# A change to a kernel

A Trainium2 kernel in raw Bass. Each change is traced through the code before it is run; then its result is given, and at the end why.

## The inputs

From the reference program:

~~~python
D_MODEL = 1024
BATCH = 1
SEQ = 256
DEPTH = 4
CHUNK = 64
Q_BLOCK = 128
N_MIXERS = 3
RMS_EPS = 1e-6
NEG_INF = -1e30
SB_HEADS = 16
SB_HEAD_DIM = 64
MLA_HEADS = 16
MLA_NOPE = 64
MLA_ROPE = 32
MLA_V = 64
MLA_Q_RANK = 384
MLA_KV_RANK = 256
ROPE_THETA = 10000.0
SWA_Q_HEADS = 16
SWA_KV_HEADS = 4
SWA_HEAD_DIM = 64
SWA_WINDOW = 128
SWA_WINDOW_CHUNKS = SWA_WINDOW // CHUNK
SWA_KEYS = SWA_WINDOW_CHUNKS * CHUNK
REL_BUCKETS = 32
REL_MAX_DIST = 128
FFN_HIDDEN = -(-8 * D_MODEL // (3 * 256)) * 256
N_SB = (DEPTH + 2) // 3
N_MLA = (DEPTH + 1) // 3
N_SWA = DEPTH // 3
kernel_name = 'interleaved_stickbreak_mla_swa_sink_trunk'
_drawn_inputs = setup_inputs
def setup_inputs(seed: int = 0) -> dict:
    key = jax.random.key(seed)
    ks = iter(jax.random.split(key, 32))
    def w(shape, fan_in):
        return jax.random.normal(next(ks), shape, jnp.float32) * fan_in ** -0.5
    def gain(shape):
        return 1.0 + 0.02 * jax.random.normal(next(ks), shape, jnp.float32)
    def small(shape, s=0.02):
        return s * jax.random.normal(next(ks), shape, jnp.float32)
    D = D_MODEL
    swa_qkv_w = (SWA_Q_HEADS + 2 * SWA_KV_HEADS) * SWA_HEAD_DIM
    return {
        'x': jax.random.normal(next(ks), (BATCH, SEQ, D), jnp.float32),
        'attn_norm': gain((DEPTH, D)),
        'ffn_norm': gain((DEPTH, D)),
        'final_norm': gain((D,)),
        'rel_bias': small((REL_BUCKETS, SWA_Q_HEADS), 0.5),
        'sb_w_qkv': w((N_SB, D, 3 * SB_HEADS * SB_HEAD_DIM), D),
        'sb_w_o': w((N_SB, SB_HEADS * SB_HEAD_DIM, D), SB_HEADS * SB_HEAD_DIM),
        'mla_w_down': w((N_MLA, D, MLA_Q_RANK + MLA_KV_RANK + MLA_ROPE), D),
        'mla_q_norm': gain((N_MLA, MLA_Q_RANK)),
        'mla_kv_norm': gain((N_MLA, MLA_KV_RANK)),
        'mla_w_uq': w((N_MLA, MLA_Q_RANK, MLA_HEADS * (MLA_NOPE + MLA_ROPE)), MLA_Q_RANK),
        'mla_w_ukv': w((N_MLA, MLA_KV_RANK, MLA_HEADS * (MLA_NOPE + MLA_V)), MLA_KV_RANK),
        'mla_w_o': w((N_MLA, MLA_HEADS * MLA_V, D), MLA_HEADS * MLA_V),
        'swa_w_qkv': w((N_SWA, D, swa_qkv_w), D),
        'swa_b_qkv': small((N_SWA, swa_qkv_w)),
        'swa_sinks': small((N_SWA, SWA_Q_HEADS), 0.5),
        'swa_w_o': w((N_SWA, SWA_Q_HEADS * SWA_HEAD_DIM, D), SWA_Q_HEADS * SWA_HEAD_DIM),
        'swa_b_o': small((N_SWA, D)),
        'ffn_w_gate': w((DEPTH, D, FFN_HIDDEN), D),
        'ffn_w_up': w((DEPTH, D, FFN_HIDDEN), D),
        'ffn_w_down': w((DEPTH, FFN_HIDDEN, D), FFN_HIDDEN),
    }
def setup_inputs(seed=0):
    import zlib
    import numpy as np
    out = dict(_drawn_inputs(seed))
    spreads = {}
    factors = {'final_norm': 9.047,
     'mla_q_norm': 8.0,
     'mla_kv_norm': 8.0,
     'swa_b_qkv': 21.956,
     'swa_sinks': 64.0,
     'swa_b_o': 22.312,
     'rel_bias': 6.766}
    for name, (base, spread) in spreads.items():
        noise = np.random.default_rng([zlib.crc32(name.encode()), seed]).standard_normal(out[name].shape)
        drawn = base * np.exp(spread * noise) if base else spread * noise
        out[name] = __import__('jax').numpy.asarray(drawn.astype(out[name].dtype))
    for name, factor in factors.items():
        out[name] = (out[name] * factor).astype(out[name].dtype)
    return out
~~~

## The kernel

This version passes the check below. Parts that the changes do not touch are left out, as marked.

~~~python
import math
from collections import namedtuple
from contextlib import ExitStack
import numpy as np
import concourse.bass as bass
from concourse import mybir
FP32 = mybir.dt.float32
FP32R = mybir.dt.float32r
BF16 = mybir.dt.bfloat16
ALU = mybir.AluOpType
ACT = mybir.ActivationFunctionType
AX_X = mybir.AxisListType.X
P = 128
D = 1024
SEQ = 256
DEPTH = 4
CHUNK = 64
HEADS = 16
HD = 64
KT = D // P
# ... lines 21 to 23 left out
FFN_T = FFN // P
# ... lines 25 to 50 left out
FFN_BASE = [MIXER_BASE[i] + MIXER_UNITS[i] for i in range(DEPTH)]
# ... lines 52 to 54 left out
PIECES = [(u, c * UNIT // n, (c + 1) * UNIT // n) for u, n in enumerate((4, 4, 2)) for c in range(n)]
# ... lines 56 to 58 left out
C_IDENT, C_NEGTRI, C_NEGONE, C_ONE, C_KSUM = (i * P for i in range(5))
# ... lines 60 to 67 left out
MASKS = C_WIDTH - C_TABLE
G_NORM = 0
G_CQ = G_NORM + 8 * NORMS
G_BQK = G_CQ + 6
G_BO = G_BQK + 10
G_SINK = G_BO + 8
G_WIDTH = G_SINK + GROUPS
def trunk(nc, w, x_in, consts, gains, bv, rel_rows, rel_scratch, out):
    ctx = ExitStack()
    with ctx:
        def sb(name, shape, dt=FP32):
            return ctx.enter_context(nc.sbuf_tensor(name, shape, dt))
        def sem(name):
            return ctx.enter_context(nc.semaphore(name))
        raw = [sb(f"raw{i}", [P, UNIT]) for i in range(RAW_SLOTS)]
        w_hi = [sb(f"w_hi{i}", [P, UNIT], FP32R) for i in range(SPLIT_SLOTS)]
        w_lo = [sb(f"w_lo{i}", [P, UNIT], FP32R) for i in range(SPLIT_SLOTS)]
        x = sb("x", [P, KT, SEQ])
        x_split = sb("x_split", [P, KT, 2, SEQ], FP32R)
        x_hi, x_lo = x_split[:, :, 0, :], x_split[:, :, 1, :]
        shared = -(-nc.sbuf_base // 32) * 32
        sb("shared", [P, SHARED // 4])
        def placed(name, shape, dt, at):
            return nc.alloc_sbuf_tensor_at(name, shape, dt, offset=shared + at)
# ... lines 92 to 103 stand in the diff
        bv_rows = sb("bv_rows", [P, 256])
        rel_bias = sb("rel_bias", [P, GROUPS, P])
        rel_lut = sb("rel_lut", [16, 192])
        rel_in = sb("rel_in", [REL_BUCKETS, 16])
        ident_b = sb("ident_b", [P, P], BF16)
        mask_b = sb("mask_b", [P, MASKS], BF16)
        sq = sb("sq", [P, SEQ])
        sq_sum = sb("sq_sum", [P, SEQ])
        ss = sb("ss", [P, 2, SEQ])
        RW = 514
        ms = sb("ms", [P, RW])
        guess = sb("guess", [P, RW])
        rstd = sb("rstd", [P, RW])
        rstd_c = sb("rstd_c", [P, RW])
# ... lines 118 to 126 stand in the diff
        lat = v_all[:, 0:2, :].rearrange("p a n -> p (a n)")[:, 0:6 * SEQ].rearrange("p (k s) -> p k s", s=SEQ)
        lat_hi, lat_lo = o_hi, o_lo
        def pair(b):
            return bank[b][:, :].rearrange("p (a s) -> p a s", a=2)
        def buf(i, n):
            return scratch[:, i * n:(i + 1) * n]
        def both(t):
            return t.unsqueeze(1).to_broadcast([P, 2, SEQ])
        def out_pair(j):
            return x[:, 2 * j:2 * j + 2, :]
        last_squares = scratch[:, 5 * 512:5 * 512 + SEQ]
        def own(h):
# ... lines 139 to 149 stand in the diff
        def gain(n, k):
            return vec[:, G_NORM + 8 * n + k:G_NORM + 8 * n + k + 1]
        raw_loaded = [sem(f"raw_loaded{i}") for i in range(RAW_SLOTS)]
        hi_done = sem("hi_done")
        lo_done = sem("lo_done")
        unit_used = sem("unit_used")
        act_step = sem("act_step")
# ... lines 157 to 169 left out
        neg_tri_done = sem("neg_tri_done")
        cast_done = sem("cast_done")
# ... lines 172 to 177 left out
        out_ready = sem("out_ready")
        out_stored = sem("out_stored")
        def signals(tag, names):
            return namedtuple(f"Signals_{tag}", names)(*(sem(f"{n}_{tag}") for n in names.split()))
# ... lines 182 to 193 stand in the diff
            return w_hi[slot][:, t * n:(t + 1) * n], w_lo[slot][:, t * n:(t + 1) * n]
        block = ctx.enter_context(nc.Block())
        @block.sync
        def _(sp):
            def piece(i):
                u, first, last = PIECES[i]
                sp.dma_start(raw[u][:, first:last], w[u, :, first:last]).then_inc(piece_loaded[i], 16)
            sp.dma_start(x[:, 0:4, :], x_in[:, 0:4, :]).then_inc(x_loaded[0], 16)
            for i in range(4):
                piece(i)
            sp.dma_start(x[:, 4:8, :], x_in[:, 4:8, :]).then_inc(x_loaded[1], 16)
            for i in range(4, 8):
                piece(i)
            sp.dma_start(table[:, 0:C_KSUM], consts[:, 0:C_KSUM]).then_inc(one_loaded, 16)
            for i in range(8, 10):
                piece(i)
            with sp.Fori(0, UNITS // RAW_SLOTS - 1) as turn:
                for s in range(RAW_SLOTS):
                    sp.wait_ge(lo_done, turn * RAW_SLOTS + (s + 1))
                    sp.dma_start(raw[s][:, :], w[turn * RAW_SLOTS + (RAW_SLOTS + s), :, :]).then_inc(raw_loaded[s], 16)
            for j in range(PAIRS):
                sp.wait_ge(out_ready, j + 1)
                sp.dma_start(out[:, 2 * j:2 * j + 2, :], out_pair(j)).then_inc(out_stored, 16)
            sp.wait_ge(out_stored, 16 * PAIRS)
        @block.gpsimd
        def _(pool):
            steps = [0]
            def step(ins):
                steps[0] += 1
                ins.then_inc(pool_step, 1)
                pool.wait_ge(pool_step, steps[0])
            def masks():
                pool.wait_ge(one_loaded, 16)
                pool.tensor_copy(ident_b[:, :], ident).then_inc(cast_done, 1)
                pool.wait_ge(masks_loaded, 16)
                pool.tensor_copy(mask_b[:, :], scratch[:, 0:MASKS]).then_inc(cast_done, 1)
            def model_squares(n):
                tiles = KT if n < NORMS - 1 else KT - 1
                for k in range(tiles):
                    if n == 0:
                        pool.wait_ge(x_loaded[k // 4], 16)
                    elif n < NORMS - 1:
                        pool.wait_ge(norm.lo, 8 * n + k + 1)
                    else:
                        pool.wait_ge(norm.x_new, 8 * (n - 1) + k + 1)
                    dst = sq_sum if k == 0 else sq
                    step(pool.tensor_tensor(dst[:, :], x[:, k, :], x[:, k, :], ALU.mult))
                    if k == tiles - 1:
                        pool.tensor_tensor(ss[:, 0, :], sq_sum[:, :], sq[:, :], ALU.add).then_inc(norm.ss, 1)
# ... lines 243 to 247 left out
            def ffn_products(i):
                f, past = ffn, FFN_CHUNKS * i
                def hidden(c):
                    pool.wait_ge(f.silu, past + c + 1)
                    pool.wait_ge(f.u_new, past + c + 1)
                    pool.tensor_tensor(buf(3, 512), buf(2, 512), buf(1, 512), ALU.mult).then_inc(f.hid, 1)
# ... lines 254 to 257 left out
            def latent_squares():
                c = latent
                m = mixer[1]
                pool.wait_ge(norm.rstd, 2 + 1)
                pool.tensor_tensor(rope_k[:, :], rstd[:, 0:SEQ], table[:, C_KROPE:C_KROPE + SEQ],
                                   ALU.mult).then_inc(m.rope_tab, 1)
                for count, (half, tiles) in enumerate(((1, range(KV_TILE, KV_TILE + KVR_T)),
                                                       (0, range(Q_TILE, Q_TILE + QR_T)))):
                    for k in tiles:
                        pool.wait_ge(c.c_new, k // 2 + 1)
                        dst = sq_sum if k == tiles[0] else sq
                        step(pool.tensor_tensor(dst[:, 0:SEQ], lat[:, k, :], lat[:, k, :], ALU.mult))
                        if k == tiles[-1]:
                            pool.tensor_tensor(ss[:, half, :], sq_sum[:, 0:SEQ], sq[:, 0:SEQ],
                                               ALU.add).then_inc(c.ss, 1)
                            pool.wait_ge(c.ss, count + 1)
                        elif k > tiles[0]:
                            step(pool.tensor_tensor(sq_sum[:, 0:SEQ], sq_sum[:, 0:SEQ], sq[:, 0:SEQ], ALU.add))
            def mla_products():
                m = mixer[1]
                for h in range(HEADS):
                    pool.wait_ge(m.inv_new, h + 1)
                    pr, s = buf(h % 4, 384), small[:, h % 4, :]
# ... lines 281 to 298 stand in the diff
                    pool.wait_ge(m.r_new, g + 1)
                    pr = buf(g % 4, 512).rearrange("p (c s) -> p c s", c=4)
                    r = small[:, g % 4, 12:16].unsqueeze(2).to_broadcast([P, 4, P])
                    pool.tensor_tensor(pr, pr, r, ALU.mult).then_inc(m.p_new, 1)
            def relative_bias():
                pool.wait_ge(lut_copied, 1)
                rows = rel_lut[:, :].unsqueeze(1).to_broadcast([16, CHUNK, 192])
                pool.dma_start(rel_scratch, rows).then_inc(lut_stored, 16)
# ... lines 307 to 309 left out
                                  [[191, CHUNK], [2 * CHUNK * 192, GROUPS], [1, P]])
                    pool.dma_start(rel_bias[HD * a:HD * a + HD, :, :], src).then_inc(rel_loaded, 16)
            for i in range(DEPTH):
                model_squares(2 * i)
# ... lines 314 to 321 stand in the diff
                    latent_squares()
                    mla_products()
                elif i == 2:
                    swa_products()
# ... lines 326 to 329 left out
        def _(act):
            steps = [0]
            def step(ins):
                steps[0] += 1
                ins.then_inc(act_step, 1)
                return steps[0]
            def split(u):
                if u >= UNITS:
                    return
                slot = u % RAW_SLOTS
                act.wait_ge(raw_loaded[slot], 16 * (u // RAW_SLOTS))
                act.wait_ge(unit_used, u - SPLIT_SLOTS + 1)
                act.activation(w_hi[slot][:, :], raw[slot][:, :], ACT.Copy).then_inc(hi_done, 1)
            def split_piece(i):
                u, first, last = PIECES[i]
                act.wait_ge(piece_loaded[i], 16)
                act.activation(w_hi[u][:, first:last], raw[u][:, first:last],
                               ACT.Copy).then_inc(hi_done if last == UNIT else piece_hi, 1)
            def norm_hi(n, k):
                if n:
                    act.wait_ge(norm.x_new, 8 * (n - 1) + k + 1)
                act.activation(x_hi[:, k, :], x[:, k, :], ACT.Identity, scale=gain(n, k)).then_inc(norm.hi, 1)
            def first_guess(s, count, first, last):
                act.wait_ge(s.ms, count)
                t = step(act.activation(guess[:, first:last], ms[:, first:last], ACT.Ln))
                act.wait_ge(act_step, t)
                act.activation(guess[:, first:last], guess[:, first:last], ACT.Exp, scale=-0.5).then_inc(s.guess, 1)
# ... lines 357 to 364 left out
            def value_half(m, b_used, n, half):
                act.wait_ge(unit_used, b_used)
                act.wait_ge(norm.rstd, n + 1)
                for t in range(2):
                    act.activation(v_all[:, t, 512 * half:512 * half + 512], bank[SB_V_BANKS[half][t]][:, :],
                                   ACT.Identity, scale=rstd[:, SEQ + t:SEQ + t + 1]).then_inc(m.v_new, 1)
            def stick_breaking(i):
                m, b, n = mixer[i], MIXER_BASE[i], 2 * i
                split(b + 3)
                first_guess(norm, n + 1, 0, SEQ + TOKEN_SUMS[n])
                split(b + 4)
                value_half(m, b + 2, n, 0)
                split(b + 5)
# ... lines 378 to 412 stand in the diff
                for p in range(KT):
# ... lines 414 to 421 stand in the diff
                out_projection(i)
            def latent_attention(i):
                m, b, n, c = mixer[i], MIXER_BASE[i], 2 * i, latent
                def latent_hi(k):
                    act.wait_ge(c.c_new, k // 2 + 1)
                    act.activation(lat_hi[:, k, :], lat[:, k, :], ACT.Identity,
                                   scale=vec[:, G_CQ + k:G_CQ + k + 1]).then_inc(c.hi, 1)
                split(b + 3)
                first_guess(norm, n + 1, 0, SEQ + TOKEN_SUMS[n])
# ... lines 431 to 437 left out
                act.activation(k_all[HD:P, 0, :], bank[0][HD:P, 0:SEQ], ACT.Copy).then_inc(m.krope_new, 1)
                act.wait_ge(m.krope_new, 1)
                act.dma_start(k_all[HD:P, 1:HEADS, :],
                              k_all[HD:P, 0:1, :].to_broadcast([HD, HEADS - 1, SEQ])).then_inc(m.kfill, 16)
                split(b + 5)
                def value_part(t, half):
# ... lines 444 to 447 left out
                    act.activation(v_all[:, t, 512 * half:512 * half + 512], bank[MLA_V_BANKS[2 * t + half]][:, :],
                                   ACT.Identity, scale=rstd_c[:, 512 + t:513 + t]).then_inc(m.v_new, 1)
# ... lines 450 to 466 left out
                def copy_pt(h):
                    act.wait_ge(m.pt, h + 1)
                    if h >= 4 and h % 2 == 0:
                        act.wait_ge(m.av, h // 2 - 1)
                    act.activation(buf(4 + h % 4, 384), bank[6 + h % 2][:, 0:384], ACT.Copy).then_inc(m.pt_new, 1)
                def out_hi(p):
                    act.wait_ge(m.av, p + 1)
                    act.activation(o_hi[:, p, :], bank[p % 2][:, 0:SEQ], ACT.Copy).then_inc(m.o_hi, 1)
# ... lines 475 to 488 left out
            def window_attention(i):
                m, b, n = mixer[i], MIXER_BASE[i], 2 * i
                def biased(t):
                    for a in range(2):
                        act.wait_ge(m.q_tmp, t + 1)
                        tile = (8 + a) if t == 0 else 2 * (t - 1) + a
                        dst = k_all[:, a, :].rearrange("p (c s) -> p c s", c=4) if t == 0 else window_q(t - 1)[:, :, a, :]
                        src = buf(4 + t % 2, 512)[:, a * SEQ:(a + 1) * SEQ].rearrange("p (c s) -> p c s", c=4)
                        act.activation(dst, src, ACT.Identity,
                                       bias=vec[:, G_BQK + tile:G_BQK + tile + 1]).then_inc(m.q_new, 1)
                def exps(g):
# ... lines 500 to 503 left out
                    for c in range(4):
                        act.activation(sc[:, c * P:(c + 1) * P], sc[:, c * P:(c + 1) * P], ACT.Exp,
                                       bias=s[:, 4 + c:5 + c], accum_out=s[:, 8 + c:9 + c]).then_inc(m.exp_new, 1)
                    act.activation(s[:, 0:4], s[:, 4:8], ACT.Exp,
                                   bias=vec[:, G_SINK + g:G_SINK + g + 1]).then_inc(m.sink_new, 1)
                def copy_pt(g):
# ... lines 510 to 512 left out
                    if g >= 2:
                        act.wait_ge(m.av, g - 1)
                    pt, to = bank[6 + g % 2], buf(4 + g % 2, 512)
                    act.activation(to[0:HD, 0:P], pt[0:HD, 0:P], ACT.Copy).then_inc(m.pt_new, 1)
                    act.activation(to[:, P:512], pt[:, P:512], ACT.Copy).then_inc(m.pt_new, 1)
                def out_hi(r):
                    act.wait_ge(m.av, 2 * r + 2)
                    act.activation(o_hi[:, 2 * r:2 * r + 2, :], pair(r), ACT.Copy).then_inc(m.o_hi, 1)
# ... lines 521 to 545 left out
            def swiglu(i):
# ... lines 547 to 566 left out
                for _, is_split, e in DOWN_EVENTS:
# ... lines 568 to 571 left out
                    elif e == KT - 1:
                        act.wait_ge(norm.x_new, 8 * n + KT)
                        act.activation(last_squares, x[:, e, :], ACT.Square).then_inc(squared, 1)
                        act.wait_ge(squared, 1)
                        act.activation(x[:, e, :], x[:, e, :], ACT.Identity, scale=gain(n + 1, e)).then_inc(scaled, 1)
# ... lines 577 to 589 left out
            act.dma_start(table[:, C_KSUM:C_TABLE], consts[:, C_KSUM:C_TABLE]).then_inc(table_loaded, 16)
# ... lines 591 to 597 left out
        def _(dve):
            steps = [0]
            def step(ins):
                steps[0] += 1
                ins.then_inc(dve_step, 1)
                dve.wait_ge(dve_step, steps[0])
            def split(u):
                if u >= UNITS:
                    return
                slot = u % RAW_SLOTS
                dve.wait_ge(hi_done, u + 1)
                dve.tensor_tensor(w_lo[slot][:, :], raw[slot][:, :], w_hi[slot][:, :].bitcast(FP32),
                                  ALU.subtract).then_inc(lo_done, 1)
            def split_piece(i):
                u, first, last = PIECES[i]
# ... lines 613 to 616 left out
                dve.tensor_tensor(w_lo[u][:, first:last], raw[u][:, first:last],
                                  w_hi[u][:, first:last].bitcast(FP32),
                                  ALU.subtract).then_inc(lo_done if last == UNIT else piece_lo, 1)
            def norm_lo(n, k):
                dve.wait_ge(norm.hi, 8 * n + k + 1)
                dve.scalar_tensor_tensor(x_lo[:, k, :], x[:, k, :], gain(n, k), x_hi[:, k, :].bitcast(FP32),
                                         ALU.mult, ALU.subtract).then_inc(norm.lo, 1)
            def refine(s, count, first, last, dst):
                dve.wait_ge(s.guess, count)
# ... lines 626 to 628 left out
                dve.scalar_tensor_tensor(r, r, 1.5, g, ALU.add, ALU.mult).then_inc(s.rstd, 1)
                dve.wait_ge(s.rstd, count)
            def mean_square(n):
                width = SEQ + TOKEN_SUMS[n]
                dve.wait_ge(norm.sums, n + 1)
                dve.tensor_scalar(ms[:, 0:width], bank[6][:, 0:width], 1.0 / D, EPS, ALU.mult,
                                  ALU.add).then_inc(norm.ms, 1)
# ... lines 636 to 639 left out
            def out_projection(i):
                u, n = FFN_BASE[i] - 4, 2 * i + 1
                def add(t):
                    if t == 6:
                        dve.wait_ge(norm.six, i + 1)
# ... lines 645 to 647 left out
                    if i == 2:
                        dve.scalar_tensor_tensor(x[:, t, :], src, vec[:, G_BO + t:G_BO + t + 1], x[:, t, :], ALU.add,
                                                 ALU.add).then_inc(norm.x_new, 1)
                    else:
                        dve.tensor_tensor(x[:, t, :], src, x[:, t, :], ALU.add).then_inc(norm.x_new, 1)
# ... lines 653 to 660 left out
                add(4)
                add(5)
# ... lines 663 to 665 left out
                add(6)
                norm_lo(n, 6)
                add(7)
                norm_lo(n, 7)
                split(u + SPLIT_SLOTS + 3)
            def out_lo(m, dst, src, hi):
                dve.tensor_tensor(dst, src, hi.bitcast(FP32), ALU.subtract).then_inc(m.o_lo, 1)
            def stick_breaking(i):
                m, b, n = mixer[i], MIXER_BASE[i], 2 * i
                mean_square(n)
                split(b + 3)
                refine(norm, n + 1, 0, SEQ + TOKEN_SUMS[n], rstd)
                for u in range(b + 4, b + 7):
                    split(u)
                def qk(p):
                    dve.wait_ge(unit_used, b + 5 + p)
                    src = bank[4 + p % 2]
# ... lines 683 to 719 stand in the diff
            def latent_attention(i):
                m, b, n, c = mixer[i], MIXER_BASE[i], 2 * i, latent
                def latent_lo(k, count):
                    dve.wait_ge(c.hi, count)
                    dve.scalar_tensor_tensor(lat_lo[:, k, :], lat[:, k, :], vec[:, G_CQ + k:G_CQ + k + 1],
                                             lat_hi[:, k, :].bitcast(FP32), ALU.mult, ALU.subtract).then_inc(c.lo, 1)
# ... lines 726 to 732 left out
                for count, k in enumerate((0, 1, 3)):
                    latent_lo(k, count + 1)
                split(b + 4)
                dve.wait_ge(c.sums, 1)
                dve.tensor_scalar(ms[:, SEQ:514], bank[7][:, 0:258], 1.0 / KV_RANK, EPS, ALU.mult,
                                  ALU.add).then_inc(c.ms, 1)
# ... lines 739 to 762 left out
                dve.wait_ge(c.sums, 2)
                dve.tensor_scalar(ms[:, 0:SEQ], bank[1][:, 0:SEQ], 1.0 / Q_RANK, EPS, ALU.mult,
                                  ALU.add).then_inc(c.ms, 1)
# ... lines 766 to 793 left out
                def lo(p):
                    dve.wait_ge(m.o_hi, p + 1)
# ... lines 796 to 817 left out
            def window_attention(i):
# ... lines 819 to 825 left out
                def windows():
                    dve.wait_ge(bv_loaded, 16)
                    for t in range(3):
# ... lines 829 to 832 left out
                        dst = v_all[:, t, 0:256] if t < 2 else v_all[:, 0, 256:512]
                        dve.scalar_tensor_tensor(dst, bank[t][:, 0:256], rstd[:, SEQ + t:SEQ + t + 1], bv_rows[:, :],
                                                 ALU.mult, ALU.add).then_inc(m.v_new, 1)
                def scores(g):
# ... lines 837 to 844 left out
                    bias = rel_bias[:, g, :].unsqueeze(1).to_broadcast([P, 4, P])
# ... lines 846 to 889 left out
            def swiglu(i):
# ... lines 891 to 895 left out
                def gate(c):
# ... lines 897 to 899 left out
                    dve.tensor_tensor(tok(buf(0, 512)), pair(GATE_BANKS[c % 2]), both(R), ALU.mult).then_inc(f.g_new, 1)
                def up(c):
# ... lines 902 to 904 left out
                    dve.tensor_tensor(tok(buf(1, 512)), pair(UP_BANKS[c % 2]), both(R), ALU.mult).then_inc(f.u_new, 1)
                def hid_lo_part(c):
                    dve.wait_ge(f.hi, past + c + 1)
                    dve.tensor_tensor(hid_split[:, 2 * c:2 * c + 2, 1, :], tok(buf(3, 512)),
                                      hid_split[:, 2 * c:2 * c + 2, 0, :].bitcast(FP32), ALU.subtract).then_inc(f.lo, 1)
# ... lines 910 to 916 left out
                def add(t):
# ... lines 918 to 923 left out
                    dve.tensor_tensor(x[:, t, :], halves[:, 0, :], x[:, t, :], ALU.add).then_inc(norm.x_new, 1)
# ... lines 925 to 931 left out
            dve.memset(k_all[:, 0:2, :], 0.0).then_inc(zeros_set, 1)
# ... lines 933 to 951 left out
        def _(pe):
# ... lines 953 to 971 left out
            def part(u, b, xt, tiles, new=None, count=None):
                for k in tiles:
                    if new is not None:
                        pe.wait_ge(new, count(k))
# ... lines 976 to 983 left out
            def model_sums(n):
                if n == 0:
                    pe.wait_ge(one_loaded, 16)
                pe.wait_ge(norm.ss, n + 1)
# ... lines 988 to 991 left out
                for t, first in enumerate((0, P, CHUNK)[:TOKEN_SUMS[n]]):
                    last = pe.matmul(bank[6][:, SEQ + t:SEQ + t + 1], ss[:, 0, first:first + P], ones[:, 0:1],
                                     start=True, stop=True)
                last.then_inc(norm.sums, 1)
            def o_tile(k):
                return o_split[:, k, :, :]
            def out_part(i, j, tiles):
# ... lines 999 to 1001 left out
                part(u, 4 + j, o_tile, tiles, mixer[i].o_lo, lambda k: k // per_count + 1)
            def out_rest(i):
                done, u = 16 * i, FFN_BASE[i] - 2
                pe.wait_ge(norm.x_new, done + 2)
                two_tiles(u, 4, o_tile)
                pe.wait_ge(lo_done, u + 2)
                pe.wait_ge(norm.x_new, done + 4)
                for k in range(KT):
                    last = product(bank[5][:, 0:SEQ], w_tile((u + 1) % 3, k), o_tile(k), k == 0, k == KT - 1)
                last.then_inc(norm.six, 1)
                for k in range(KT):
                    last = product(bank[OUT_LAST_BANK][:, 0:SEQ], w_tile((u + 1) % 3, KT + k), o_tile(k), k == 0,
                                   k == KT - 1)
# ... lines 1015 to 1025 stand in the diff
                for half in range(2):
                    for kq in range(2):
                        u = b + 2 * half + kq
                        if i or half:
                            pe.wait_ge(lo_done, u + 1)
                        for k in range(4):
                            kk = 4 * kq + k
# ... lines 1033 to 1037 left out
                            if half == 0:
                                pe.wait_ge(norm.lo, 8 * n + kk + 1)
                            for t in range(2):
                                xt = tuple(v[:, kk, t * P:(t + 1) * P] for v in (x_hi, x_lo))
                                last = moving_weights(bank[SB_V_BANKS[half][t]][:, :], w_tile(u % 3, k, 512), xt, kk == 0,
                                                        kk == KT - 1)
                        last.then_inc(unit_used, 1)
                        if half == 0 and kq == 1:
                            model_sums(n)
                def qk(p, tiles=range(KT)):
                    if tiles[0] == 0:
                        if p >= 2:
# ... lines 1050 to 1091 stand in the diff
                if i == 0:
                    pe.wait_ge(rel_in_loaded, 16)
                    pe.wait_ge(table_loaded, 16)
                    pe.wait_ge(cast_done, 2)
                    pe.matmul(bank[7][0:16, 0:192], rel_in[:, :], table[0:REL_BUCKETS, C_ONEHOT:C_ONEHOT + 192],
                              start=True, stop=True).then_inc(lut_summed, 1)
                qk(1, range(0, 4))
                for p in range(KT):
                    if p == 1:
                        pe.wait_ge(m.v_new, 4)
# ... lines 1102 to 1108 left out
                    elif p == KT - 2:
# ... lines 1110 to 1120 left out
            def latent_attention(i):
# ... lines 1122 to 1134 left out
                pe.wait_ge(c.ss, 1)
                latent_sums(1, 7, (0, 1)).then_inc(c.sums, 1)
# ... lines 1137 to 1150 left out
                for t in range(2):
                    for half in range(2):
# ... lines 1153 to 1159 left out
                        if t == half == 0:
                            pe.wait_ge(c.ss, 2)
                            pe.matmul(bank[1][:, 0:SEQ], ones, ss[:, 0, :], start=True, stop=True).then_inc(c.sums, 1)
                def queries(r):
                    if r < 4:
                        pe.wait_ge(m.v_new, r + 1)
# ... lines 1166 to 1181 left out
                def logits(h):
# ... lines 1183 to 1189 left out
                    for first in (CHUNK, SEQ + CHUNK):
                        pe.matmul(z[:, first:first + CHUNK], ident_b[:, :], mla_mask[:, first:first + CHUNK],
                                  start=first == CHUNK, stop=False, skip_group_check=True)
                    pe.matmul(z[:, 0:P], q_all[:, h, 0:P], k_all[:, h, 0:P], start=False, stop=False,
                              skip_group_check=True)
                    pe.matmul(z[:, P:384], q_all[:, h, P:SEQ], k_all[:, h, :], start=False, stop=True,
                              skip_group_check=True).then_inc(m.logits, 1)
                def transposes(h):
# ... lines 1198 to 1202 left out
                    for j in range(3):
                        last = pe.transpose(bank[6 + h % 2][:, j * P:(j + 1) * P], buf(h % 4, 384)[:, j * P:(j + 1) * P],
                                            ident)
                    last.then_inc(m.pt, 1)
                def values(h):
                    if h < 0:
                        return
                    p = h // 2
# ... lines 1211 to 1217 stand in the diff
                    queries(r)
                pe.wait_ge(m.k_new, 8)
                logits(0)
                logits(1)
# ... lines 1222 to 1227 left out
                for h in range(HEADS):
# ... lines 1229 to 1231 left out
                    if h == HEADS - 2:
                        out_part(i, 0, range(0, 6))
                out_part(i, 0, range(6, 7))
                values(HEADS - 1)
# ... lines 1236 to 1239 left out
            def window_attention(i):
# ... lines 1241 to 1282 left out
                def values(g):
# ... lines 1284 to 1287 left out
                    at, cols = buf(4 + g % 2, 512), slice(HD * (2 * kt + g % 2), HD * (2 * kt + g % 2) + HD)
                    shifted = slice(256 + cols.start, 256 + cols.stop)
                    dst = pair(g // 2)
                    windows = (v_all[0:CHUNK, 0, cols], v_all[:, 0, cols], v_all[:, 0, shifted], v_all[:, 1, cols])
                    for c, v in enumerate(windows):
                        rows = slice(0, CHUNK if c == 0 else P)
                        last = pe.matmul(dst[r, :, c * CHUNK:(c + 1) * CHUNK], v, at[rows, c * P:(c + 1) * P],
                                         start=True, stop=True)
                    last.then_inc(m.av, 1)
                logits(0)
                logits(1)
                pe.wait_ge(norm.ms, n + 1)
# ... lines 1300 to 1303 left out
                pe.wait_ge(m.v_new, 3)
# ... lines 1305 to 1317 left out
            def swiglu(i):
                f, b, n, past = ffn, FFN_BASE[i], 2 * i + 1, FFN_CHUNKS * i
                pe.wait_ge(norm.x_new, 8 * n - 2)
# ... lines 1321 to 1329 left out
                for t in range(KT):
                    if t >= 2:
                        pe.wait_ge(norm.x_new, 8 * n + t - 1)
                    for k in range(FFN_T):
                        at = t * FFN_T + k
# ... lines 1335 to 1430 left out
def kernel(**inputs):
# ... lines 1432 to 1442 left out
    bias = a["swa_b_qkv"][0]
# ... lines 1444 to 1464 left out
~~~

## The check

Each version is built for the chip and then run in the instruction-level simulator with its race detector on. The run must end, and the outputs must be finite and agree with the reference within bounds. A version can fail by a data race, a semaphore race, a deadlock, NaN or inf, wrong values, a read of memory that it has not written, or a refusal by the build. The simulator fills memory that was never written with NaN and refuses most reads of bytes that still belong to an earlier tile. The race detector takes semaphore waits and drains, with what follows from them, as order. Queue order serves between TensorE's matmuls and transposes, except in the row-tile case below; on another engine it does not order a compute instruction's write after an earlier compute instruction's read, whatever the distance. It also counts as data races, when nothing orders them, two engines on one PSUM bank and 32-partition quadrant, reads included; two matmuls from different row tiles of one tiling mode into one bank and quadrant; and two Pool instructions in which different Q7 cores both read or both write the same 16 partitions, the cores being counted from each operand's start partition. A wait on an engine's compute instruction covers its earlier compute instructions. Most reads of SBUF or PSUM bytes last written under another tensor's name are refused, padding included.

## Change 1, to the kernel above

~~~diff
--- before.py
+++ after.py
@@ -92,12 +92,14 @@
         q_all = placed("q_all", [P, HEADS, SEQ], FP32, 0)
         k_all = placed("k_all", [P, HEADS, SEQ], FP32, 4 * HEADS * SEQ)
         v_all = placed("v_all", [P, 2, D], FP32, 8 * HEADS * SEQ)
-        qk_parts = placed("qk_parts", [P, 5, SEQ], FP32R, 8 * HEADS * SEQ + 8 * D)
+        q_split = placed("q_split", [P, 2, 2, SEQ], FP32R, 4 * KT * SEQ)
+        k_split = placed("k_split", [P, 2, SEQ], FP32R, 4 * HEADS * SEQ + 4 * KT * SEQ)
         hid_split = placed("hid_split", [P, FFN_T, 2, SEQ], FP32R, 0)
         o_split = sb("o_split", [P, KT, 2, SEQ], FP32R)
         o_hi, o_lo = o_split[:, :, 0, :], o_split[:, :, 1, :]
-        soft_split = sb("soft_split", [P, 2, 2, 384], FP32R)
-        neg_tri = sb("neg_tri", [P, P], FP32R)
+        soft_split = sb("soft_split", [P, 2, 768], FP32R)
+        neg_sums = sb("neg_sums", [P, 2 * P], FP32R)
+        neg_tri, neg_one = neg_sums[:, 0:P], neg_sums[:, P:2 * P]
         scratch = sb("scratch", [P, 6 * 512])
         table = sb("table", [P, C_TABLE])
         vec = sb("vec", [P, G_WIDTH])
@@ -118,9 +120,10 @@
         rope_q = sb("rope_q", [P, SEQ])
         rope_k = sb("rope_k", [P, SEQ])
         small = sb("small", [P, 4, 16])
-        bank = [ctx.enter_context(nc.psum_tensor(f"bank{i}", [P, 512], FP32)) for i in range(8)]
+        scores_bank = [ctx.enter_context(nc.psum_tensor(f"scores{i}", [P, 1024], FP32)) for i in range(2)]
+        bank = [scores_bank[i // 2][:, 512 * (i % 2):512 * (i % 2) + 512] for i in range(4)]
+        bank += [ctx.enter_context(nc.psum_tensor(f"bank{i}", [P, 512], FP32)) for i in range(4, 8)]
         ident = table[:, C_IDENT:C_IDENT + P]
-        neg_one = table[:, C_NEGONE:C_NEGONE + P]
         ones = table[:, C_ONE:C_ONE + P]
         k_sum = table[:, C_KSUM:C_KSUM + P]
         sb_mask, mla_mask, all_neg = mask_b[:, 0:384], mask_b[:, 384:768], mask_b[:, 768:832]
@@ -139,11 +142,8 @@
             return slice(HD * h, HD * h + HD)
         def others(h):
             return own(1 - h)
-        key_parts = [qk_parts[:, h, :] for h in range(2)]
-        query_parts = [qk_parts[:, 2 + h, :] for h in range(2)]
-        query_low = qk_parts[:, 4, :]
-        def soft_parts(low):
-            return [soft_split[:, h, low, :] for h in range(2)]
+        def head_blocks(v):
+            return v.rearrange("p (h b q) -> p h b q", h=2, b=2)
         def window_q(r):
             return q_all[:, 2 * r:2 * r + 2, :].rearrange("p a s -> p (a s)").rearrange(
                 "p (c a s) -> p c a s", c=4, a=2)
@@ -182,12 +182,12 @@
         norm = signals("norm", "six x_new hi lo ss sums ms guess rstd")
         latent = signals("lat", "c_new hi lo ss sums ms guess rstd")
         mixer = [
-            signals("m0", "v_new qk_new k_hi q_hi k_lo q_lo z ln softplus sp_lo sums att av o_hi o_lo"),
+            signals("m0", "v_new qk_new q_zero k_hi q_hi k_lo q_lo z ln softplus sp_lo sums att av o_hi o_lo"),
             signals("m1", "q_part q_new rope_tab rot_in krope_sum krope_new kfill k_part k_new v_part v_new logits max_new "
                           "exp_new inv_new p_new pt pt_new av o_hi o_lo"),
             signals("m2", "q_tmp q_new v_new v_part logits s_new s_max m_new exp_new sink_new r_new p_new pt pt_new av "
                           "o_hi o_lo"),
-            signals("m3", "v_new qk_new k_hi q_hi k_lo q_lo z ln softplus sp_lo sums att av o_hi o_lo"),
+            signals("m3", "v_new qk_new q_zero k_hi q_hi k_lo q_lo z ln softplus sp_lo sums att av o_hi o_lo"),
         ]
         ffn = signals("ffn", "g_new u_new silu hid hi lo acc")
         def w_tile(slot, t, n=P):
@@ -281,18 +281,11 @@
                     pool.tensor_scalar(pr[:, 0:P], pr[:, 0:P], s[:, 6:7], 1.0, ALU.mult, ALU.mult).then_inc(m.p_new, 1)
                     pool.tensor_scalar(pr[:, P:384], pr[:, P:384], s[:, 7:8], 1.0, ALU.mult,
                                        ALU.mult).then_inc(m.p_new, 1)
-            def query_lows(i):
-                m = mixer[i]
-                pool.wait_ge(norm.ss, 2 * i + 1)
-                if i == 0:
-                    pool.wait_ge(cast_done, 2)
-                for p in range(KT):
-                    for h in range(2):
-                        if p + h:
-                            pool.wait_ge(m.q_lo, 2 * p + h)
-                        pool.wait_ge(m.q_hi, 4 * p + h + 1)
-                        pool.tensor_tensor(query_low[own(h), :], q_all[own(h), p, :],
-                                           query_parts[h][own(h), :].bitcast(FP32), ALU.subtract).then_inc(m.q_lo, 1)
+            def query_zeros(i):
+                if i:
+                    pool.wait_ge(norm.x_new, 16 * i)
+                for h in range(2):
+                    pool.memset(q_split[others(h), :, h, :], 0.0).then_inc(mixer[i].q_zero, 1)
             def swa_products():
                 m = mixer[2]
                 for g in range(GROUPS):
@@ -314,8 +307,7 @@
                 if i == 0:
                     masks()
                 if i % 3 == 0:
-                    query_lows(i)
-                    pool.wait_ge(mixer[i].q_lo, 2 * KT)
+                    query_zeros(i)
                 if i == 0:
                     relative_bias()
                 if i == 1:
@@ -378,35 +370,26 @@
                 value_half(m, b + 4, n, 1)
                 split(b + 6)
                 def qk_hi(p):
+                    act.wait_ge(m.qk_new, 2 * p + 2)
+                    act.activation(k_split[:, 0, :], k_all[:, p, :], ACT.Copy).then_inc(m.k_hi, 1)
                     for h in range(2):
-                        act.wait_ge(m.qk_new, 2 * p + 2)
-                        act.activation(key_parts[h][own(h), :], k_all[own(h), p, :],
-                                       ACT.Copy).then_inc(m.k_hi, 1)
-                    for rows in (own, others):
-                        for h in range(2):
-                            act.activation(query_parts[h][rows(h), :], q_all[own(h), p, :],
-                                           ACT.Copy).then_inc(m.q_hi, 1)
+                        act.activation(q_split[own(h), 0, h, :], q_all[own(h), p, :], ACT.Copy).then_inc(m.q_hi, 1)
                 qk_hi(0)
                 split(b + 7)
                 if i == 0:
                     act.wait_ge(one_loaded, 16)
-                    act.activation(neg_tri[:, :], table[:, C_NEGTRI:C_NEGTRI + P], ACT.Copy).then_inc(neg_tri_done, 1)
+                    act.activation(neg_sums[:, :], table[:, C_NEGTRI:C_NEGTRI + 2 * P], ACT.Copy).then_inc(neg_tri_done, 1)
                 def soft(p):
-                    e = [buf(h, 384) for h in range(2)]
-                    t = [0, 0]
-                    for h in range(2):
-                        act.wait_ge(m.z, 2 * p + h + 1)
-                        t[h] = step(act.activation(e[h], bank[2 * (p % 2) + h][:, 0:384], ACT.Abs))
-                    for h in range(2):
-                        act.wait_ge(act_step, t[h])
-                        t[h] = step(act.activation(e[h], e[h], ACT.Exp, scale=-1.0))
-                    for h in range(2):
-                        act.wait_ge(act_step, t[h])
-                        act.activation(e[h], e[h], ACT.Ln, bias=1.0).then_inc(m.ln, 1)
+                    e, z = buf(0, 768), scores_bank[p % 2][:, 0:768]
+                    act.wait_ge(m.z, p + 1)
+                    t = step(act.activation(e, z, ACT.Abs))
+                    act.wait_ge(act_step, t)
+                    t = step(act.activation(e, e, ACT.Exp, scale=-1.0))
+                    act.wait_ge(act_step, t)
+                    act.activation(e, e, ACT.Ln, bias=1.0).then_inc(m.ln, 1)
                 def weights(p):
-                    for h in range(2):
-                        act.wait_ge(m.sums, 2 * p + h + 1)
-                        act.activation(buf(4 + h, 384), bank[2 * (p % 2) + h][:, 0:384], ACT.Exp).then_inc(m.att, 1)
+                    act.wait_ge(m.sums, p + 1)
+                    act.activation(buf(2, 768), scores_bank[p % 2][:, 0:768], ACT.Exp).then_inc(m.att, 1)
                 def out_hi(p):
                     act.wait_ge(m.av, p + 1)
                     act.activation(o_hi[:, p, :], bank[6 + p % 2][:, 0:SEQ], ACT.Copy).then_inc(m.o_hi, 1)
@@ -414,8 +397,8 @@
                     soft(p)
                     if p > 0:
                         out_hi(p - 1)
-                        split(b + 7 + p)
                     if p < KT - 1:
+                        split(b + 8 + p)
                         qk_hi(p + 1)
                     weights(p)
                 out_hi(KT - 1)
@@ -683,37 +666,35 @@
                     dve.scalar_tensor_tensor(q_all[:, p, :], src[:, 0:SEQ], SB_SCALE, R, ALU.mult,
                                              ALU.mult).then_inc(m.qk_new, 1)
                     dve.tensor_tensor(k_all[:, p, :], src[:, SEQ:512], R, ALU.mult).then_inc(m.qk_new, 1)
-                sp_hi, sp_lo = soft_parts(0), soft_parts(1)
-                def key_low(p):
+                sp_hi, sp_lo = soft_split[:, 0, :], soft_split[:, 1, :]
+                def qk_low(p):
+                    dve.wait_ge(m.k_hi, p + 1)
+                    dve.tensor_tensor(k_split[:, 1, :], k_all[:, p, :], k_split[:, 0, :].bitcast(FP32),
+                                      ALU.subtract).then_inc(m.k_lo, 1)
                     for h in range(2):
-                        dve.wait_ge(m.k_hi, 2 * p + h + 1)
-                        kk = key_parts[h]
-                        dve.tensor_tensor(kk[others(h), :], k_all[own(h), p, :], kk[own(h), :].bitcast(FP32),
-                                          ALU.subtract).then_inc(m.k_lo, 1)
+                        dve.wait_ge(m.q_hi, 2 * p + h + 1)
+                        dve.tensor_tensor(q_split[own(h), 1, h, :], q_all[own(h), p, :],
+                                          q_split[own(h), 0, h, :].bitcast(FP32), ALU.subtract).then_inc(m.q_lo, 1)
                 qk(0)
-                key_low(0)
+                qk_low(0)
                 if i == 0:
                     dve.wait_ge(lut_summed, 1)
                     dve.tensor_copy(rel_lut[:, :], bank[7][0:16, 0:192]).then_inc(lut_copied, 1)
-                split(b + 7)
                 for p in range(KT):
-                    for h in range(2):
-                        dve.wait_ge(m.ln, 2 * p + h + 1)
-                        for dst in (buf(2 + h, 384), sp_hi[h]):
-                            dve.scalar_tensor_tensor(dst, bank[2 * (p % 2) + h][:, 0:384], 0.0, buf(h, 384),
-                                                     ALU.max, ALU.add).then_inc(m.softplus, 1)
+                    split(b + 7 + p)
+                    dve.wait_ge(m.ln, p + 1)
+                    for dst in (sp_hi, buf(1, 768)):
+                        dve.scalar_tensor_tensor(dst, scores_bank[p % 2][:, 0:768], 0.0, buf(0, 768),
+                                                 ALU.max, ALU.add).then_inc(m.softplus, 1)
                     if p < KT - 1:
                         qk(p + 1)
-                    for h in range(2):
-                        dve.wait_ge(m.softplus, 4 * p + 2 * h + 2)
-                        dve.tensor_tensor(sp_lo[h], buf(2 + h, 384), sp_hi[h].bitcast(FP32),
-                                          ALU.subtract).then_inc(m.sp_lo, 1)
+                    dve.wait_ge(m.softplus, 2 * p + 2)
+                    dve.tensor_tensor(sp_lo, buf(1, 768), sp_hi.bitcast(FP32), ALU.subtract).then_inc(m.sp_lo, 1)
                     if p < KT - 1:
-                        key_low(p + 1)
+                        qk_low(p + 1)
                     if p > 0:
                         dve.wait_ge(m.o_hi, p)
                         out_lo(m, o_lo[:, p - 1, :], bank[6 + (p - 1) % 2][:, 0:SEQ], o_hi[:, p - 1, :])
-                        split(b + 7 + p)
                 dve.wait_ge(m.o_hi, KT)
                 out_lo(m, o_lo[:, KT - 1, :], bank[6 + (KT - 1) % 2][:, 0:SEQ], o_hi[:, KT - 1, :])
                 out_projection(i)
@@ -1015,11 +996,11 @@
                 last.then_inc(unit_used, 1)
             def head_rows(h):
                 return slice(HD * (h % 2), HD * (h % 2) + HD)
-            def weighted_values(h, dst, at):
+            def weighted_values(h, dst, first, second):
                 cols = slice(HD * h, HD * h + HD)
-                pe.matmul(dst[head_rows(h), 0:SEQ], v_all[:, 0, cols], at[:, 0:SEQ], start=True, stop=False,
+                pe.matmul(dst[head_rows(h), 0:SEQ], v_all[:, 0, cols], first, start=True, stop=False,
                           skip_group_check=True)
-                return pe.matmul(dst[head_rows(h), P:SEQ], v_all[:, 1, cols], at[:, SEQ:384], start=False, stop=True,
+                return pe.matmul(dst[head_rows(h), P:SEQ], v_all[:, 1, cols], second, start=False, stop=True,
                                  skip_group_check=True)
             def stick_breaking(i):
                 m, b, n = mixer[i], MIXER_BASE[i], 2 * i
@@ -1050,42 +1031,50 @@
                             pe.wait_ge(m.qk_new, 2 * p - 2)
                         pe.wait_ge(lo_done, b + 4 + p + 1)
                     part(b + 4 + p, 4 + p % 2, x_tile, tiles)
+                def score_banks(p):
+                    return bank[2 * (p % 2)], bank[2 * (p % 2) + 1][:, 0:SEQ]
                 def logits(p):
-                    pe.wait_ge(m.qk_new, 2 * p + 2)
-                    for h in range(2):
-                        for first in (0, SEQ):
-                            pe.matmul(bank[2 * (p % 2) + h][:, first:first + P], ident_b[:, :],
-                                      sb_mask[:, first:first + P], start=first == 0, stop=False, skip_group_check=True)
-                    for h in range(2):
-                        z, kk, qq, ql = bank[2 * (p % 2) + h], key_parts[h], query_parts[h], query_low
-                        pe.wait_ge(m.k_lo, 2 * p + h + 1)
-                        pe.wait_ge(m.q_hi, 4 * p + h + 3)
-                        pe.matmul(z[:, 0:SEQ], kk[:, 0:P], qq, start=False, stop=False, skip_group_check=True)
-                        pe.matmul(z[:, SEQ:384], kk[:, P:SEQ], qq[:, P:SEQ], start=False, stop=False,
+                    early, late = score_banks(p)
+                    mask = head_blocks(mask_b[:, 0:512])[:, :, 0, :]
+                    pe.matmul(head_blocks(early)[:, :, 0, :], ident_b[:, :], mask, start=True, stop=False,
+                              skip_group_check=True)
+                    pe.matmul(late, ident_b[:, :], mask, start=True, stop=False, skip_group_check=True)
+                    if p == 0:
+                        pe.wait_ge(m.q_zero, 2)
+                    for key_low, query_low in ((0, 0), (1, 0), (0, 1)):
+                        if query_low:
+                            pe.wait_ge(m.q_lo, 2 * p + 2)
+                        elif key_low:
+                            pe.wait_ge(m.k_lo, p + 1)
+                        else:
+                            pe.wait_ge(m.q_hi, 2 * p + 2)
+                            pe.wait_ge(m.k_hi, p + 1)
+                        kk, qq = k_split[:, key_low, :], q_split[:, query_low, :, :]
+                        pe.matmul(early, kk[:, 0:P], qq.rearrange("p h s -> p (h s)"), start=False, stop=query_low == 1,
                                   skip_group_check=True)
-                        pe.wait_ge(m.q_lo, 2 * p + h + 1)
-                        r = own(h)
-                        pe.matmul(z[:, 0:SEQ], kk[r, 0:P], ql[r, :], start=False, stop=False, skip_group_check=True)
-                        pe.matmul(z[:, SEQ:384], kk[r, P:SEQ], ql[r, P:SEQ], start=False, stop=True,
-                                  skip_group_check=True).then_inc(m.z, 1)
+                        last = pe.matmul(late, kk[:, P:SEQ], qq[:, :, P:SEQ], start=False, stop=query_low == 1,
+                                         skip_group_check=True)
+                    last.then_inc(m.z, 1)
                 def keep_sums(p):
+                    early, late = score_banks(p)
                     if i == p == 0:
                         pe.wait_ge(neg_tri_done, 1)
-                    for h in range(2):
-                        z = bank[2 * (p % 2) + h]
-                        for part_, done, count in ((0, m.softplus, 4 * p + 2 * h + 2),
-                                                   (1, m.sp_lo, 2 * p + h + 1)):
-                            pe.wait_ge(done, count)
-                            pe.matmul(z[:, 0:384], neg_tri[:, :], soft_parts(part_)[h], start=False,
-                                      stop=False, skip_group_check=True)
-                        pe.matmul(z[:, P:SEQ], neg_one, buf(2 + h, 384)[:, SEQ:384], start=False, stop=True,
-                                  skip_group_check=True).then_inc(m.sums, 1)
+                    for low, done, count in ((0, m.softplus, 2 * p + 1), (1, m.sp_lo, p + 1)):
+                        pe.wait_ge(done, count)
+                        sp = soft_split[:, low, :]
+                        pe.matmul(early, neg_tri, sp[:, 0:512], start=False, stop=False, skip_group_check=True)
+                        pe.matmul(late, neg_tri, sp[:, 512:768], start=False, stop=low == 1, skip_group_check=True)
+                        last = pe.matmul(head_blocks(early)[:, :, 1, :], neg_one, sp[:, 512:768], start=False,
+                                         stop=low == 1, skip_group_check=True)
+                    last.then_inc(m.sums, 1)
                 def values(p):
                     if p >= 2:
                         pe.wait_ge(m.o_lo, p - 1)
+                    pe.wait_ge(m.att, p + 1)
+                    at = buf(2, 768)
                     for h in range(2):
-                        pe.wait_ge(m.att, 2 * p + h + 1)
-                        last = weighted_values(2 * p + h, bank[6 + p % 2], buf(4 + h, 384))
+                        last = weighted_values(2 * p + h, bank[6 + p % 2], at[:, SEQ * h:SEQ * h + SEQ],
+                                               at[:, 512 + P * h:512 + P * h + P])
                     last.then_inc(m.av, 1)
                 pe.wait_ge(m.v_new, 2)
                 qk(0)
@@ -1211,7 +1200,8 @@
                     if h % 2 == 0 and p >= 2:
                         pe.wait_ge(m.o_lo, p - 1)
                     pe.wait_ge(m.pt_new, h + 1)
-                    last = weighted_values(h, bank[p % 2], buf(4 + h % 4, 384))
+                    at = buf(4 + h % 4, 384)
+                    last = weighted_values(h, bank[p % 2], at[:, 0:SEQ], at[:, SEQ:384])
                     if h % 2:
                         last.then_inc(m.av, 1)
                 for r in range(4):
~~~

### Trace

1. The hunks in order, without judgement.
   - Layout: `qk_parts` goes. `q_split` (4096 B) is placed at 8192 and `k_split` (2048 B) at 24576. `soft_split` becomes [P,2,768], and `neg_sums` holds both sum matrices.
   - PSUM: banks 0-3 become views of two [P,1024] tensors, and the fp32 `neg_one` goes.
   - Helpers and signals: `head_blocks` is new, and so is `q_zero`.
   - Pool: `query_lows` and the final `q_lo` wait go, and `query_zeros` comes.
   - ScalarE: `qk_hi`, `soft`, `weights` and the place of `split` change.
   - VectorE: `qk_low`, softplus over 768 columns in a new destination order, and the place of `split` change.
   - TensorE: `weighted_values`, `logits`, `keep_sums` and `values` change, and the MLA call is adapted.

2. Placement. `q_all` spans bytes 0 to 16383, and stick-breaking uses rows p = 0..7, which are bytes 0 to 8191. `q_split` then fills 8192 to 12287. `k_all` starts at 16384 and its eight rows end at 24575, so `k_split` fills 24576 to 26623. Neither meets live rows. `q_split[own(h), ...]` is written by ScalarE and VectorE, and `others(h)` by the memset, so all bytes are written under that name before logits, which waits for `q_zero` 2. This closes.

3. Score layout. `early` holds h0 q0:256 and h1 q0:256 against keys 0:128. `late` holds q128:256 of both heads against keys 128:256, in columns 512:768. The mask matmul writes blocks 0:128 and 256:384 of `early` with `start=True`, which clears the whole bank's bits. The next `start=False` product adds in those blocks and overwrites the other two. Each matmul stays in one bank with at most 512 columns. It uses both `sb_mask` diagonal blocks side by side; the mask data is not printed, so their equality stays open.

4. Are the three products complete? (0,0) waits `q_hi` 2p+2 and `k_hi` p+1, (1,0) waits `k_lo` p+1, and (0,1) waits `q_lo` 2p+2. For p=0 these are 2, 1, 1, 2; for p=7 they are 16, 8, 8, 16. ScalarE gives two `q_hi` and one `k_hi` per p, and VectorE gives matching lows. The zero rows keep the heads apart. The counts agree.

5. Can `qk_hi(p+1)` overwrite `q_split` while logits(p) reads it? On ScalarE it follows `soft(p)`, which waited `m.z` p+1, raised by the last logits matmul. `k_split` is likewise covered: the VectorE reads of p precede `q_lo`, for which the logits waited. Closed.

6. Split order. ScalarE splits b+7, then b+8+p for p=0..6, ending at b+14. VectorE splits b+7+p for p=0..7, also ending at b+14. ScalarE at p waits `unit_used` b+6+p, which is `qk(p+1)`; VectorE's own `qk(p+1)` waits the same value. VectorE needs `hi_done` b+8+p, produced by ScalarE one trip earlier. No cycle shows in the printed lines.

7. Softplus against the keep sums. VectorE now runs `for dst in (sp_hi, buf(1, 768))`, and each `scalar_tensor_tensor` reads `scores_bank[p % 2][:, 0:768]` and raises `softplus` by one. For p=0, value 1 means `sp_hi` is written; value 2 means `buf(1,768)` is written and the second PSUM read is over. Does TensorE wait for 2? `keep_sums` lists `(0, m.softplus, 2 * p + 1)`, so it waits for 1. It then issues `pe.matmul(early, neg_tri, sp[:, 0:512], start=False, ...)` into bank 0, and into `late` in bank 1.

8. Does another wait cover the second read? The `sp_lo` wait stands in the second trip of the loop, after three matmuls have written. `neg_tri_done` comes from ScalarE ahead of `soft(0)` and says nothing of VectorE's softplus reads. PE's earlier waits for logits(0) precede the softplus. A wait placed in the left-out PE loop would have to cover the second softplus read before `keep_sums`, as one for `softplus` 2 or `sp_lo` 1 would, and no printed line suggests one. The old loop waited 4p+2h+2, after both reads of that head. At p=0 the wait is 1 of 2, at p=3 it is 7 of 8, and at p=7 it is 15 of 16: each leaves one read open.

9. Effect. The second instruction reads banks 2(p%2) and 2(p%2)+1 in all four quadrants while TensorE adds into them. The Trainium skill's PSUM page says that a TensorE write and a VectorE access on one bank and quadrant at once collide, with no arbitration by hardware. It is also a plain overlap of bytes, and the residual `buf(1,768) - sp_hi` would be corrupted if the add landed first.

10. Pool order. The removed `query_lows` held waits on `norm.ss`, `cast_done` 2, `q_hi` and each previous `q_lo`, and a final wait for `q_lo` 2*KT followed its call. Now, for i=0, `masks()` issues the copy to `mask_b` over partitions 0:128, and `query_zeros(0)` immediately issues the memset of partitions 64:128. Counted from the operand's start, core 0 writes partitions 64-79 there, while core 4 writes them in the copy. The Trainium skill's GPSIMD page says consecutive Pool instructions are no barrier between cores. Nothing between the two waits for `cast_done`, so by the check's rule this is a second unordered pair. The two memsets use cores 0-3 on disjoint partitions and do not clash with each other.

11. Remaining reuse. `buf(0,768)` is rewritten by `soft(p+1)` after `weights(p)`, which waited `sums` p+1. `buf(2,768)` is rewritten after `out_hi(p)`, which waited `av` p+1. `soft_split` is rewritten only after `ln` p+2, itself behind `sums`. `at[:, SEQ*h...]` and `at[:, 512+P*h...]` match the layout. `neg_sums` copies two adjacent table blocks, covered by `one_loaded`. These close.

12. Weighing. Two unordered pairs are found: the Pool copy against the memset, met early in layer 0, and the second softplus read against the `keep_sums` writes, present in every pair of heads. Both are missing orders, and neither depends on a rare schedule to be unordered. Wrong values would only follow from them. The forecast is a report from the race detector.

Verdict before the run: it fails with a data race (chance of passing: 3 in 100).

### Result

The version was refused by the build.

~~~text
AssertionError: memset: ap has dtype dt.float32r, which MEMSET cannot write (the compiler back end fails NEFF generation with NCC_IXCG864, an ISA check); memset a float32 bitcast of the access pattern instead, ap.bitcast(dt.float32), which fills it with the constant's float32 bits (a float32r matmul truncates the low 12 mantissa bits of whatever the tile holds)
  line 1451, in kernel: trunk(nc, dram["w"], dram["x_in"], dram["consts"], dram["gains"], dram["bv"], dram["rel_rows"], scratch, out)
  line 218, in trunk: @block.gpsimd
  line 310, in _: query_zeros(i)
  line 288, in query_zeros: pool.memset(q_split[others(h), :, h, :], 0.0).then_inc(mixer[i].q_zero, 1)
~~~

## Trying a fix

The build refuses the Pool memset because its output has dtype float32r. Change 1 places `q_split` as FP32R, and `query_zeros` passes `q_split[others(h), :, h, :]` unchanged. The line must keep the zeros but name them as FP32, as the message offers; the matmul operands can stay FP32R. The other printed memset writes `k_all`, which is FP32. The refusal stands before two missing orders of the same change. In step 10 the memset of partitions 64:128 follows full-height Pool writes with no wait. Layer 3 has this too, behind the final `norm.ss` add, so `query_zeros` needs `norm.ss` 2i+1 and, in layer 0, `cast_done` 2. In step 7 the keep sums need `softplus` 2p+2.

~~~diff
--- before.py
+++ after.py
@@ -283,8 +283,11 @@
                                        ALU.mult).then_inc(m.p_new, 1)
             def query_zeros(i):
+                pool.wait_ge(norm.ss, 2 * i + 1)
+                if i == 0:
+                    pool.wait_ge(cast_done, 2)
                 if i:
                     pool.wait_ge(norm.x_new, 16 * i)
                 for h in range(2):
-                    pool.memset(q_split[others(h), :, h, :], 0.0).then_inc(mixer[i].q_zero, 1)
+                    pool.memset(q_split[others(h), :, h, :].bitcast(FP32), 0.0).then_inc(mixer[i].q_zero, 1)
             def swa_products():
                 m = mixer[2]
@@ -1060,5 +1063,5 @@
                     if i == p == 0:
                         pe.wait_ge(neg_tri_done, 1)
-                    for low, done, count in ((0, m.softplus, 2 * p + 1), (1, m.sp_lo, p + 1)):
+                    for low, done, count in ((0, m.softplus, 2 * p + 2), (1, m.sp_lo, p + 1)):
                         pe.wait_ge(done, count)
                         sp = soft_split[:, low, :]
~~~

The cast keeps shape and bytes, so the memset should build. Pool itself raises `norm.ss` to 1 and 7 and `cast_done` to 2 before the new waits, and VectorE raises `softplus` to 2p+2 without needing the sums, so no cycle arises. What remains is the left-out TensorE loop: `logits` now issues its mask products before any wait, and their bank reuse likely rests on unprinted order. The odds favour a pass. Chance of passing: 75 in 100.

The patched version passed the check.

The run confirms that the build accepts the float32 view and that the three edits together pass; the patched version was not run on a chip. The patch cures the refusal. No run tested the Pool waits or `softplus` 2p+2 alone. In layer 0 `cast_done` 2 already covers the `norm.ss` add. "with no wait" is false for layer 3: the wait for `norm.x_new` 48 stands there, but does not cover that add. The early start of the keep sums is given up; the forecast's bank reuse guessed at left-out lines.

## Why change 1 failed

The deciding rule comes from the message: MEMSET cannot write float32r. Before the change no printed Pool memset wrote the split tiles; `query_lows` wrote its FP32R output by subtraction. The cast names the same bytes, and 0.0 has only zero bits, so truncating low mantissa bits leaves it unchanged and the zero rows still keep the heads apart.

By the check's rules two further orders were missing, though no run reported them. Different Q7 cores may not write the same 16 partitions in two unordered Pool instructions; the removed `query_lows` waited for `norm.ss` and, in layer 0, `cast_done` 2. A VectorE read and a TensorE write in one bank and quadrant also need an order, which the old count 4p+2h+2 gave. That this second order is missing rests on the printed lines, since most of the TensorE loop that calls `keep_sums` is left out.

On a chip. The build refuses this version, so no program exists and nothing reaches a chip.

The trace in hindsight. Step 2 went wrong. It noted the bytes "`others(h)` by the memset" and checked place, name and the `q_zero` wait, but assumed that a memset may write the tile's dtype. Reading the `FP32R` declaration beside the memset poses the question; knowledge of the MEMSET rule was needed to answer it.

Steps 7 to 9 describe an order that is missing as far as the printed lines show: 2p+1 covers only the `sp_hi` write. The patched version waits for 2p+2, which also covers the second PSUM read.

Step 10's core mismatch also holds by the stated rule, but it omits a neighbour: the last add into `ss` of `model_squares(2 * i)` is not waited for in the printed lines before the memset of partitions 64 to 127, at `i == 3` as well; part of `model_squares` is left out. The patched version waits for `norm.ss` and, at `i == 0`, `cast_done` 2. Neither fault was reported by a run.

Step 12 ranked only missing orders, though a build refusal precedes any race report, so its forecast of a report from the race detector was false.

To carry over. When a change adds a memset on a tile, compare the tile's declared dtype with what MEMSET may write: by this message a float32r target is refused, and a memset of zeros can go through a float32 bitcast of the same access pattern.
